# A change to a kernel

A Trainium2 kernel in raw Bass for eight cores. Each change is traced through the code before it is run; then its result is given, and at the end why.

## The inputs

From the reference program:

~~~python
D_MODEL = 1024
BATCH = 16
SEQ = 2048
DEPTH = 1
N_HEADS = 8
N_KV_HEADS = 2
HEAD_DIM = 64
Q_WIDTH = N_HEADS * HEAD_DIM
KV_WIDTH = N_KV_HEADS * HEAD_DIM
ROPE_THETA = 500000.0
ROT_FRACTION = 4
IDX_HEADS = 8
IDX_DIM = 64
IDXQ_WIDTH = IDX_HEADS * IDX_DIM
TOPK_MAX = 256
Q_BLOCK = 128
CONV_DIM = 512
CONV_WIDTH = 3
N_BRANCHES = 2
IN_SPLIT_SIZES = (Q_WIDTH, KV_WIDTH, KV_WIDTH, IDXQ_WIDTH, IDX_DIM, IDX_HEADS,
                  CONV_DIM, CONV_DIM, CONV_DIM, N_BRANCHES * D_MODEL)
IN_WIDTH = Q_WIDTH + 2 * KV_WIDTH + IDXQ_WIDTH + IDX_DIM + IDX_HEADS + 3 * CONV_DIM + N_BRANCHES * D_MODEL
N_GROUPS = 4
EXPERTS_PER_GROUP = 8
N_EXPERTS = N_GROUPS * EXPERTS_PER_GROUP
EXPERT_TOPK = 2
D_EXPERT = 512
EXPERT_BLOCK = 128
LN_EPS = 1e-5
DEEPNORM_ALPHA = (2 * DEPTH) ** 0.25
DEEPNORM_BETA = (8 * DEPTH) ** -0.25
def setup_inputs(seed: int = 0) -> dict:
    key = jax.random.key(seed)
    ks = jax.random.split(key, 20)
    nrm = jax.random.normal
    L = DEPTH
    v_lo = Q_WIDTH + KV_WIDTH
    v_hi = v_lo + KV_WIDTH
    w_in = nrm(ks[1], (L, D_MODEL, IN_WIDTH), jnp.float32) * D_MODEL ** -0.5
    w_in = w_in.at[:, :, v_lo:v_hi].multiply(DEEPNORM_BETA)
    return {
        "x": nrm(ks[0], (BATCH, SEQ, D_MODEL), jnp.float32),
        "w_in": w_in,
        "gate_bias": 0.01 * nrm(ks[2], (L, N_BRANCHES * D_MODEL), jnp.float32),
        "w_attn_up": nrm(ks[3], (L, Q_WIDTH, D_MODEL), jnp.float32) * Q_WIDTH ** -0.5 * DEEPNORM_BETA,
        "w_conv_up": nrm(ks[4], (L, CONV_DIM, D_MODEL), jnp.float32) * CONV_DIM ** -0.5 * DEEPNORM_BETA,
        "conv_w": nrm(ks[5], (L, CONV_WIDTH, CONV_DIM), jnp.float32) * CONV_WIDTH ** -0.5,
        "w_out": nrm(ks[6], (L, D_MODEL, D_MODEL), jnp.float32) * D_MODEL ** -0.5 * DEEPNORM_BETA,
        "ln1_g": 1.0 + 0.02 * nrm(ks[7], (L, D_MODEL), jnp.float32),
        "ln1_b": 0.02 * nrm(ks[8], (L, D_MODEL), jnp.float32),
        "router_group_w": nrm(ks[9], (L, D_MODEL, N_GROUPS), jnp.float32) * D_MODEL ** -0.5,
        "router_group_b": 0.01 * nrm(ks[10], (L, N_GROUPS), jnp.float32),
        "router_expert_w": nrm(ks[11], (L, N_GROUPS, D_MODEL, EXPERTS_PER_GROUP), jnp.float32) * D_MODEL ** -0.5,
        "router_expert_b": 0.01 * nrm(ks[12], (L, N_GROUPS, EXPERTS_PER_GROUP), jnp.float32),
        "w_gate_e": nrm(ks[13], (L, N_EXPERTS, D_MODEL, D_EXPERT), jnp.float32) * D_MODEL ** -0.5,
        "w_up_e": nrm(ks[14], (L, N_EXPERTS, D_MODEL, D_EXPERT), jnp.float32) * D_MODEL ** -0.5,
        "w_down_e": nrm(ks[15], (L, N_EXPERTS, D_EXPERT, D_MODEL), jnp.float32) * D_EXPERT ** -0.5 * DEEPNORM_BETA,
        "ln2_g": 1.0 + 0.02 * nrm(ks[16], (L, D_MODEL), jnp.float32),
        "ln2_b": 0.02 * nrm(ks[17], (L, D_MODEL), jnp.float32),
    }
~~~

## The kernel

This version passes the check below. Parts that the changes do not touch are left out, as marked.

~~~python
import numpy as np
import concourse.bass as bass
import concourse.mybir as mybir
from contextlib import ExitStack
from concourse.bass_utils import run_bass_kernel_spmd
F32 = mybir.dt.float32
BF16 = mybir.dt.bfloat16
I32 = mybir.dt.int32
ALU = mybir.AluOpType
AF = mybir.ActivationFunctionType
AXX = mybir.AxisListType.X
NCORES = 8
S = 2048
D = 1024
NT = 16
CAP = 384
NEXP = 32
ALPHA = 2.0 ** 0.25
LN_EPS = 1e-5
TOPK = 256
NEG = -1.0e30
NBF = 8
NH = 21
def bview(t, n=128):
    return t[:].bitcast(BF16).rearrange("p (c t) -> p c t", t=n)
def weave(parts):
    at = [0] * len(parts)
    for _ in range(sum(n for _, n in parts)):
        k = min((k for k in range(len(parts)) if at[k] < parts[k][1]), key=lambda k: ((at[k] + 1) / parts[k][1], k))
        next(parts[k][0])
        at[k] += 1
    for part, _ in parts:
        assert next(part, "end") == "end"
def stage(s, attn, index, search, mask, project):
    first, output, second = [], [], []
    if 0 <= s - 1 < 8:
        first.append((attn(s - 1), attn_len(s - 1)))
        output.append((mask(s - 1, True), 2))
    if 0 <= s < 8:
        first.append((search(s), search_len(s)))
        second.append((mask(s, False), len(mask_groups(s)) + 1))
    if 0 <= s + 2 < 8:
        first.append((project(s + 2), len(PROJECT)))
    if 0 <= s + 1 < 8:
        second.append((index(s + 1), len(index_steps(s + 1)) + 2))
    weave(first)
    weave(output)
    weave(second)
class Count:
    def __init__(self, sem):
        self.sem = sem
        self.n = 0
    def up(self):
        self.n += 1
        return self.sem, 1
class Turn:
    def __init__(self):
        self.n = 0
    def take(self):
        self.n += 1
        return (self.n - 1) % 2
def index_steps(q):
    out = []
    for j in range(4 * (q % 4), 4 * (q % 4) + 4):
        length = 128 * (j + 1)
        for n in range((length + 511) // 512):
            for cp in range(4):
                out.append((j, n, cp, min(512, length - n * 512)))
    return out
def index_base(q):
    return sum(len(index_steps(k)) for k in range(q))
def tile_base(t):
    return index_base(t // 4) + sum(1 for s in index_steps(t // 4) if s[0] < t % NT)
def attn_base(q):
    return sum(4 * (4 * (k % 4) + 4) for k in range(q))
def attn_len(q):
    return 4 * (4 * (q % 4) + 5)
def rounds(q):
    return 16 if q % 4 == 0 else 13
def rows_landed(t):
    return sum(48 if k >= NH else 32 for k in range(t % NBF, t + 1, NBF))
def searched(q, it):
    if q % 4 == 0:
        return [2, 3], []
    return ([0, 1], [2, 3]) if q % 4 == 1 or it % 2 == 1 else ([0, 1, 2], [3])
def sign_base(q):
    return sum(signs(k, rounds(k)) for k in range(q))
def signs(q, n):
    return sum(len(searched(q, it)[1]) for it in range(n))
def move_base(q):
    return sum(rounds(k) - 1 for k in range(q))
def mask_groups(q):
    out = []
    for jq in range(4):
        j = 4 * (q % 4) + jq
        out += [(jq, g0, min(8, j + 1 - g0)) for g0 in range(0, j + 1, 8)]
    return out
def mask_base(q):
    return sum(len(mask_groups(k)) for k in range(q))
def search_len(q):
    return 2 + 3 * rounds(q) + 1
PROJECT = (("X", 0), ("X", 1), ("Q", 0), ("K", 0), ("Q", 1), ("K", 1), ("X", 2), ("T", 0), ("Q", 2), ("K", 2), ("X", 3), ("T", 1),
           ("Q", 3), ("K", 3), ("T", 2), ("T", 3))
N_ATT = attn_base(8)
def build_program():
    nc = bass.Bass("TRN2", target_bir_lowering=False, dynamic_dma_scratch_size=4096)
    EI = "ExternalInput"
    x_d = nc.dram_tensor("x", [2, S, D], F32, kind=EI)
    wtm_d = nc.dram_tensor("w_tm", [D, 1352], F32, kind=EI)
    wfm_d = nc.dram_tensor("w_fm", [D, 3584], F32, kind=EI)
    cs_d = nc.dram_tensor("cs", [2, S, 8], F32, kind=EI)
    const_d = nc.dram_tensor("consts", [128, 320], F32, kind=EI)
    gb_d = nc.dram_tensor("gbias", [128, 16], F32, kind=EI)
    convw_d = nc.dram_tensor("convw", [128, 4, 3], F32, kind=EI)
    waup_d = nc.dram_tensor("w_aup", [512, D], F32, kind=EI)
    wcup_d = nc.dram_tensor("w_cup", [512, D], F32, kind=EI)
    wout_d = nc.dram_tensor("w_out", [D, D], F32, kind=EI)
    lnp_d = nc.dram_tensor("lnp", [4, D], F32, kind=EI)
    wr_d = nc.dram_tensor("w_r", [D, 36], F32, kind=EI)
    rb_d = nc.dram_tensor("b_r", [1, 36], F32, kind=EI)
    wg_d = nc.dram_tensor("w_gate", [NEXP, D, 512], F32, kind=EI)
    wu_d = nc.dram_tensor("w_up", [NEXP, D, 512], F32, kind=EI)
    wd_d = nc.dram_tensor("w_down", [NEXP, 512, D], F32, kind=EI)
    empty_d = nc.dram_tensor("empty_slots", [NEXP * CAP, 2], F32, kind=EI)
    rows_d = nc.dram_tensor("row_ids", [128, 32, 2, 2], F32, kind=EI)
    out_d = nc.dram_tensor("out", [2, S, D], F32, kind="ExternalOutput")
    attnT_d = nc.dram_tensor("attnT_scr", [128, 4, 2 * S], BF16, kind="Internal")
    xT_d = nc.dram_tensor("xT_scr", [8, 128, 8, 512], BF16, kind="Internal")
    h_d = nc.dram_tensor("h_scr", [2 * S, D], F32, kind="Internal")
    hbf_d = nc.dram_tensor("hbf_scr", [2 * S, D], BF16, kind="Internal")
    slot_d = nc.dram_tensor("slot_scr", [NEXP * CAP, 2], F32, kind="Internal")
    y_d = nc.dram_tensor("y_scr", [4 * S, D], F32, kind="Internal")
    wgc_d = nc.dram_tensor("wg_bf", [NEXP, D, 512], BF16, kind="Internal")
    wuc_d = nc.dram_tensor("wu_bf", [NEXP, D, 512], BF16, kind="Internal")
    wdc_d = nc.dram_tensor("wd_bf", [NEXP, 512, D], BF16, kind="Internal")
    wfmc_d = nc.dram_tensor("wfm_bf", [D, 3584], BF16, kind="Internal")
    waupc_d = nc.dram_tensor("waup_bf", [512, D], BF16, kind="Internal")
    wcupc_d = nc.dram_tensor("wcup_bf", [512, D], BF16, kind="Internal")
    woutc_d = nc.dram_tensor("wout_bf", [D, D], BF16, kind="Internal")
    def sem(name):
        return nc.alloc_semaphore(name=name)
    whole = ExitStack()
    def sbuf(frame, name, shape, dtype):
        return frame.enter_context(nc.sbuf_tensor("s_" + name, list(shape), dtype))
    def psum(name, cols):
        return whole.enter_context(nc.psum_tensor("p_" + name, [128, cols], F32))
    P01, P23 = psum("P01", 1024), psum("P23", 1024)
    P4, P5, P6, P7 = psum("P4", 512), psum("P5", 512), psum("P6", 512), psum("P7", 512)
    PAB = (P01, P23)
    R = (P4[:, 0:512], P5[:, 0:512], P6[:, 0:512])
    YB = (P4[:, 0:512], P5[:, 0:512], P7[:, 0:512])
    Q = (P01[:, 0:512], P01[:, 512:1024], P23[:, 0:512], P23[:, 512:1024])
# ... lines 153 to 157 left out
    gate_all = sbuf(whole, "gate_all", [128, 32, 2], F32)
    ident_f = consts[:, 0:128]
# ... lines 160 to 205 left out
    s_ini_dve = sem("dve_constants")
# ... lines 207 to 360 left out
    fm.close()
    s_xsb = [sem(f"slots_loaded{i}") for i in range(3)]
    s_wgb = [sem(f"wgate_loaded{i}") for i in range(3)]
    s_wub = [sem(f"wup_loaded{i}") for i in range(3)]
    s_wdb = [sem(f"wdown_loaded{i}") for i in range(3)]
    s_str = sem("slots_transposed")
    s_xsT = [sem("slotsT_copied_by_act"), sem("slotsT_copied_by_dve")]
    s_gu = sem("gate_up_product")
    s_sg = sem("silu_done")
    s_hid = sem("hidden_made")
    s_dn = sem("down_product")
    s_ylo = sem("y_low_copied")
    s_yhi = sem("y_high_copied")
    s_yst = [sem(f"y_stored{i}") for i in range(3)]
    ff = ExitStack()
    Y0 = [sbuf(ff, f"Y0_{i}", [128, D], F32) for i in range(NBF)]
    Y1 = [sbuf(ff, f"Y1_{i}", [128, D], F32) for i in range(NBF)]
    zz = [sbuf(ff, f"zz{i}", [128, D], F32) for i in range(NBF)]
    dgm = [sbuf(ff, f"dgm{i}", [128, 2, 128], F32) for i in range(4)]
    ident_a = sbuf(ff, "ident_a", [128, 128], F32)
    st6f = sbuf(ff, "st6f", [128, 4, 2, 6], F32)
    mvf = sbuf(ff, "mvf", [128, 4, 2], F32)
    sdf = sbuf(ff, "sdf", [128, 4], F32)
    rstdf = sbuf(ff, "rstdf", [128, 4], F32)
    epsb2 = sbuf(ff, "epsbb", [128, 1], F32)
    beside = sbuf(ff, "beside", [128, 6272], F32)
    hr = [sbuf(ff, f"hr{i}", [128, D], F32) for i in range(NH)]
    ln2g = sbuf(ff, "ln2g", [128, D], F32)
    ln2b = sbuf(ff, "ln2b", [128, D], F32)
    ff.close()
    s_hr = sem("first_h_loaded")
    s_Y = [sem(f"rows_loaded{i}") for i in range(NBF)]
    s_dgm = sem("gates_on_diagonal")
    s_zs = sem("rows_summed")
    s_zmv = sem("ln2_moments")
    s_zsd = sem("ln2_deviation")
    s_z1 = sem("ln2_gained")
    s_zb = sem("ln2_done")
    s_out = [sem(f"out_stored{i}") for i in range(NBF)]
    PZ = ((P01[:, 0:512], P01[:, 512:1024]), (P23[:, 0:512], P23[:, 512:1024]), (P4[:, 0:512], P5[:, 0:512]), (P6[:, 0:512], P7[:, 0:512]))
    def pe_program(pe):
        turn = Turn()
        emptied = [[], []]
        def take():
            u = turn.take()
            for signal, n in emptied[u]:
                pe.wait_ge(signal, n)
            return u
        def project(q):
            for what, tt in PROJECT:
                t = 4 * q + tt
                u = take()
                P = PAB[u]
# ... lines 414 to 437 left out
                else:
                    pe.wait_ge(s_ropeq, t + 1)
                    pe.wait_ge(s_kdup, t + 1)
                    if t == 0:
                        pe.wait_ge(s_ini_dve, 1)
                    q2 = qq[t % 2][:].rearrange("p h d -> p (h d)")
                    k2 = kk[t % 2][:].rearrange("p h r d -> p (h r d)")
# ... lines 445 to 451 left out
        def index(q):
# ... lines 453 to 456 left out
            def sum_heads(k):
                j, n, cp, N = steps[k]
                K = k0 + k
# ... lines 460 to 473 left out
            for k, (j, n, cp, N) in enumerate(steps):
                u = take()
                P = PAB[u]
# ... lines 477 to 488 left out
        def search(q):
            for _ in range(search_len(q)):
                yield
# ... lines 492 to 515 left out
        def attn(q):
# ... lines 517 to 520 left out
            def weigh_values(hp, i):
                E = e0 + hp * n_s + i
# ... lines 523 to 534 left out
            for hp in range(4):
                kvh = hp // 2
                for i in range(n_s):
                    off = max(0, i - 4 * c) * 128
                    u = take()
                    P = PAB[u]
# ... lines 541 to 609 left out
        def back_free(v):
            if v >= 3:
                of, at = (v - 3) // 16, (v - 3) % 16
                if at < 8:
                    pe.wait_ge(s_ys, 8 * of + at + 1)
                else:
                    pe.wait_ge(s_hT, 8 * of + at - 7)
        def mix(g, jj):
            if g == 0 and jj == 0:
                pe.wait_ge(s_wout, 16)
            if jj == 0:
                pe.wait_ge(s_mg, 8 * g + 8)
            for hf in range(2):
                v = 16 * g + 2 * jj + hf
                back_free(v)
                for dmc in range(8):
                    ins = pe.matmul(R[v % 3], lhsT=mergedT[:, dmc, jj * 128:(jj + 1) * 128],
                                    rhs=wout[:, dmc, hf * 512:(hf + 1) * 512], start=(dmc == 0), stop=(dmc == 7))
                ins.then_inc(s_mix, 1)
        def h_transpose(g, jj):
            t = 4 * g + jj
            pe.wait_ge(s_yb, t + 1)
            for hf in range(2):
                v = 16 * g + 8 + 2 * jj + hf
                back_free(v)
                for dc in range(4):
                    ins = pe.transpose(R[v % 3][:, dc * 128:(dc + 1) * 128], ys[jj][:, (4 * hf + dc) * 128:(4 * hf + dc + 1) * 128], ident_f)
                ins.then_inc(s_htr, 1)
        def route(g, jj):
            t = 4 * g + jj
            if t == 0:
                pe.wait_ge(s_bsm, 96)
            if jj == 0 and g > 0:
                pe.wait_ge(s_dst, g)
            pe.wait_ge(s_hT, 2 * t + 2)
            for dc in range(8):
                ins = pe.matmul(P7[:, jj * 64:jj * 64 + 36], lhsT=hT[:, dc, :], rhs=wr[:, dc, :], start=(dc == 0), stop=(dc == 7))
            ins.then_inc(s_rt, 1)
        def back(g, k):
            if k < 4:
                mix(g, k)
            if 7 <= k < 11:
                route(g, k - 7)
            if 6 <= k < 10:
                h_transpose(g, k - 6)
        def late(g, k):
            if k != 3:
                return
            pe.wait_ge(s_Mm, g + 1)
            for jj in range(4):
                dst = P7[:, 256 + jj * 32:256 + (jj + 1) * 32]
                for i in range(jj):
                    pe.matmul(dst, lhsT=ones_b[:], rhs=Mm4[:, i, :], start=(i == 0), stop=False)
                pe.matmul(dst, lhsT=tri_b[:], rhs=Mm4[:, jj, :], start=(jj == 0), stop=True)
            for jj in range(4):
                ins = pe.matmul(P7[:, 384:416], lhsT=ones_b[:], rhs=Mm4[:, jj, :], start=(jj == 0), stop=(jj == 3))
            ins.then_inc(s_rank, 1)
        def slots_transpose(ex, st):
            m = 3 * ex + st
            pe.wait_ge(s_xsb[ex % 3], 48 * (ex // 3 + 1))
            if m >= 1:
                before = m - 1
                pe.wait_ge(s_xsT[before % 3 == 1], before // 3 + 1 if before % 3 == 1 else 2 * (before // 3) + (before % 3) // 2 + 1)
            for dc in range(8):
                ins = pe.transpose(bview(P6)[:, dc, :], xsb[ex % 3][:, st, dc * 128:(dc + 1) * 128], ident_b[:])
            ins.then_inc(s_str, 1)
# ... lines 676 to 687 left out
                pe.matmul(pgu[:, 0:CAP], lhsT=wg_[:, dc, fc * 128:(fc + 1) * 128], rhs=xT_[:, dc, :], start=(dc == 0), stop=(dc == 7))
            for dc in range(8):
                ins = pe.matmul(pgu[:, 512:512 + CAP], lhsT=wu_[:, dc, fc * 128:(fc + 1) * 128], rhs=xT_[:, dc, :], start=(dc == 0), stop=(dc == 7))
            ins.then_inc(s_gu, 1)
        def down(ex):
            wd_, hid_ = wdb[ex % 3], hidT[ex % 2]
            pe.wait_ge(s_wdb[ex % 3], 16 * (ex // 3 + 1))
            pe.wait_ge(s_hid, 4 * ex + 4)
            for st in range(3):
                for hf in range(2):
                    u = 6 * ex + 2 * st + hf
                    if u >= 3:
                        pe.wait_ge((s_ylo, s_yhi)[(u - 3) % 2], (u - 3) // 2 + 1)
                    for fc in range(4):
                        ins = pe.matmul(YB[u % 3], lhsT=hid_[:, fc, st * 128:(st + 1) * 128], rhs=wd_[:, fc, hf * 512:(hf + 1) * 512],
                                        start=(fc == 0), stop=(fc == 3))
                    ins.then_inc(s_dn, 1)
        def combine(ti):
            if ti == 0:
                pe.wait_ge(s_hr, 16 * NH)
            pe.wait_ge(s_Y[ti % NBF], rows_landed(ti))
            pe.wait_ge(s_dgm, ti + 1)
            if ti == 0:
                pe.wait_ge(s_ini_dve, 7)
            if ti >= 4:
                pe.wait_ge(s_z1, 2 * (ti - 3))
            else:
                pe.wait_ge(s_ylo, 3 * NEXP)
                pe.wait_ge(s_yhi, 3 * NEXP)
            for hf in range(2):
                pe.matmul(PZ[ti % 4][hf], lhsT=ident_a[:], rhs=hr[ti % NH][:, hf * 512:(hf + 1) * 512], start=True, stop=False)
            for hf in range(2):
                pe.matmul(PZ[ti % 4][hf], lhsT=dgm[ti % 4][:, 0, :], rhs=Y0[ti % NBF][:, hf * 512:(hf + 1) * 512], start=False, stop=False)
                ins = pe.matmul(PZ[ti % 4][hf], lhsT=dgm[ti % 4][:, 1, :], rhs=Y1[ti % NBF][:, hf * 512:(hf + 1) * 512], start=False, stop=True)
            ins.then_inc(s_zs, 1)
        for s in range(-2, 9):
            stage(s, attn, index, search, mask, project)
        for k in range(12):
            front(0, k)
        for g in range(8):
            for k in range(12):
                if g + 1 < 8:
                    front(g + 1, k)
                back(g, k)
                if g > 0:
                    late(g - 1, k)
        for k in range(6):
            late(7, k)
        pe.wait_ge(s_dst, 8)
        pe.wait_ge(s_hT, 64)
        pe.wait_ge(s_slots, 16)
        pe.transpose(P6[:, 0:96], slots[:, :, 0], ident_f[0:96, 0:96])
        pe.transpose(P6[:, 128:224], slots[:, :, 1], ident_f[0:96, 0:96]).then_inc(s_slotT, 1)
        pe.wait_ge(s_row, 1)
        for st in range(3):
# ... lines 743 to 752 left out
        for ti in range(32):
            combine(ti)
    def act_program(act):
        turn = Turn()
        def project(q):
            for what, tt in PROJECT:
                t = 4 * q + tt
                P = PAB[turn.take()]
                if what == "X":
                    act.wait_ge(s_xtr, t + 1)
                    if t >= 2:
                        act.wait_ge(s_projk, t - 1)
                        act.wait_ge(s_xTst[t % 2], 16 * (t // 2))
                    act.activation(out=xTt[t % 2][:, 0:4, :], in_=P[:, 0:512].rearrange("p (c t) -> p c t", t=128), func=AF.Copy).then_inc(s_xTa, 1)
                elif what == "Q":
                    v16 = P[:].rearrange("p (h d) -> p h d", d=64)
# ... lines 769 to 772 left out
                    act.activation(out=rotq[t % 2][:], in_=v16[:, :, 0:16], func=AF.Copy)
                    act.activation(out=qq[t % 2][:, :, 16:64], in_=v16[:, :, 16:64], func=AF.Copy).then_inc(s_qcp, 1)
                elif what == "K":
                    act.wait_ge(s_projk, t + 1)
                    if t >= 1:
                        act.wait_ge(s_vwi, t)
                        act.wait_ge(s_kdup, t)
                    act.activation(out=kf[:], in_=P[:, 0:328], func=AF.Copy).then_inc(s_kcp, 1)
                else:
                    act.wait_ge(s_tr2, t + 1)
                    if tt == 0 and q >= 4:
                        act.wait_ge(s_aTst, 16 * (q - 3))
                    act.activation(out=feat_a[q % 4][:, :, tt * 128:(tt + 1) * 128], in_=bview(P)[:, 0:4, :], func=AF.Copy).then_inc(s_fta, 1)
                yield
        def index(q):
            k0 = index_base(q)
            steps = index_steps(q)
            def score_copy(k):
                j, n, cp, N = steps[k]
                if cp == 3:
                    act.wait_ge(s_mmd, k0 + k + 1)
                    if k == 3 and q >= 2:
                        act.wait_ge(s_mk, 4 * q - 4)
                    acc = (P5, P7)[(k0 + k) // 4 % 2]
                    act.activation(out=sc[q % 2][j % 4][:, n * 512:n * 512 + N], in_=acc[:, 0:N], func=AF.Copy).then_inc(s_sc, 1)
            for k, (j, n, cp, N) in enumerate(steps):
                K = k0 + k
                P = PAB[turn.take()]
# ... lines 801 to 812 left out
        def search(q):
# ... lines 814 to 817 left out
            for it in range(rounds(q)):
                by_act = searched(q, it)[1]
                for turn_i in range(3):
                    if turn_i < len(by_act):
                        jq = by_act[turn_i]
                        L = 128 * (4 * (q % 4) + jq + 1)
# ... lines 824 to 854 left out
        def attn(q):
# ... lines 856 to 858 left out
            for hp in range(4):
                for i in range(n_s):
                    P = PAB[turn.take()]
                    E = e0 + hp * n_s + i
# ... lines 863 to 870 left out
        def front(g, k):
# ... lines 872 to 883 left out
            if n >= 2:
                act.wait_ge(s_m1, n - 1)
            act.activation(out=gA2[dmc % 2][:], in_=Q[0], func=AF.Sigmoid, bias=gb[:, dmc:dmc + 1], scale=1.0).then_inc(s_gA, 1)
            act.wait_ge(s_gc, n + 1)
            if n >= 2:
                act.wait_ge(s_m2, n - 1)
            act.activation(out=gC2[dmc % 2][:], in_=Q[1], func=AF.Sigmoid, bias=gb[:, 8 + dmc:9 + dmc], scale=1.0).then_inc(s_gC, 1)
        def back(g, k):
            if k == 4:
                act.wait_ge(s_mv, g + 1)
                act.activation(out=sd4[:], in_=mvt[:, :, 1], func=AF.Sqrt, bias=epsb[:, 0:1], scale=1.0).then_inc(s_sd, 1)
            if 6 <= k < 10:
                jj = k - 6
# ... lines 897 to 900 left out
                act.activation(out=hbf[4 * (g % 2) + jj][:].rearrange("p (c q) -> p c q", c=8), in_=ys[jj][:].rearrange("p (q c) -> p c q", c=8),
                               func=AF.Copy).then_inc(s_hbf, 1)
                for hf in range(2):
                    v = 16 * g + 8 + 2 * jj + hf
                    act.wait_ge(s_htr, 2 * t + hf + 1)
                    if t > 0:
                        act.wait_ge(s_rt, t)
                    act.activation(out=hT[:, 4 * hf:4 * hf + 4, :], in_=R[v % 3].rearrange("p (c t) -> p c t", t=128), func=AF.Copy).then_inc(s_hT, 1)
        def late(g, k):
            if k == 0:
                act.wait_ge(s_gx, g + 1)
                act.activation(out=sh4[:], in_=sh4[:], func=AF.Exp).then_inc(s_gex, 1)
                act.wait_ge(s_edx, g + 1)
                act.activation(out=ed4[:], in_=ed4[:], func=AF.Exp).then_inc(s_eex, 1)
        def slots_copy(ex, st):
            m = 3 * ex + st
            act.wait_ge(s_str, m + 1)
            if ex >= 2:
                act.wait_ge(s_gu, 4 * (ex - 1))
            act.activation(out=xsT[ex % 2][:, :, st * 128:(st + 1) * 128], in_=bview(P6), func=AF.Copy).then_inc(s_xsT[0], 1)
        def gate(ex, fc):
            n = 4 * ex + fc
            act.wait_ge(s_gu, n + 1)
            if n >= 2:
                act.wait_ge(s_hid, n - 1)
            act.activation(out=sg[fc % 2][:], in_=PAB[n % 2][:, 0:CAP], func=AF.Silu).then_inc(s_sg, 1)
        def y_copy(ex):
            for st in range(3):
                n = 3 * ex + st
                act.wait_ge(s_dn, 2 * n + 1)
                if n >= 3:
                    act.wait_ge(s_yst[n % 3], 16 * (n // 3))
                act.activation(out=ysb[n % 3][:, 0:512], in_=YB[2 * n % 3], func=AF.Copy).then_inc(s_ylo, 1)
        for s in range(-2, 9):
            stage(s, attn, index, search, mask, project)
# ... lines 936 to 939 left out
                if g + 1 < 8:
                    front(g + 1, k)
                back(g, k)
                if g > 0:
                    late(g - 1, k)
        for k in range(6):
            late(7, k)
        slots_copy(0, 0)
        slots_copy(0, 2)
        gate(0, 0)
        for ex in range(NEXP):
            for fc in range(1, 4):
                if ex + 1 < NEXP and fc != 2:
                    slots_copy(ex + 1, fc - 1)
                gate(ex, fc)
            if ex + 1 < NEXP:
                gate(ex + 1, 0)
            y_copy(ex)
        act.wait_ge(s_ini_dve, 6)
        for pair in range(16):
            k = 2 * pair % 4
            act.wait_ge(s_zmv, 2 * pair + 2)
            act.activation(out=sdf[:, k:k + 2], in_=mvf[:, k:k + 2, 1], func=AF.Sqrt, bias=epsb2[:, 0:1], scale=1.0).then_inc(s_zsd, 1)
    def dve_program(dve):
        step = Count(s_dv)
        turn = Turn()
        def project(q):
            for what, tt in PROJECT:
                t = 4 * q + tt
                P = PAB[turn.take()]
                if what == "X":
                    dve.wait_ge(s_xtr, t + 1)
                    if t >= 2:
                        dve.wait_ge(s_projk, t - 1)
                        dve.wait_ge(s_xTst[t % 2], 16 * (t // 2))
                    dve.tensor_copy(out=xTt[t % 2][:, 4:8, :], in_=P[:, 512:1024].rearrange("p (c t) -> p c t", t=128)).then_inc(s_xTd, 1)
                elif what == "T":
                    dve.wait_ge(s_tr2, t + 1)
# ... lines 978 to 984 left out
        def index(q):
            k0 = index_base(q)
            steps = index_steps(q)
            def moments(k):
                j, n, cp, N = steps[k]
                w = min(512, 128 * j - 512 * n)
                if cp == 3 and j >= 2 and w > 0:
                    dve.wait_ge(s_sc, (k0 + k) // 4 + 1)
                    dve.bn_stats(out=bst[q % 2][:, j % 4, n, :], in_=sc[q % 2][j % 4][:, n * 512:n * 512 + w]).then_inc(*step.up())
            for k, (j, n, cp, N) in enumerate(steps):
                K = k0 + k
                P = PAB[turn.take()]
                if K % 2 == 1:
# ... lines 998 to 1000 left out
                    dve.tensor_scalar(out=rbuf[K % 3][:, :, 0:N], in0=P[:].rearrange("p (a n) -> p a n", a=2)[:, :, 0:N],
                                      scalar1=0.0, scalar2=None, op0=ALU.max).then_inc(s_relu_d, 1)
                if k >= 2:
                    moments(k - 2)
# ... lines 1005 to 1009 left out
        def search(q):
            c = q % 4
            n_it = rounds(q)
            def compare(it):
                dve.wait_ge(s_dv, step.n)
                dve.wait_ge(s_cnt, sign_base(q) + signs(q, it + 1))
                if it == 0:
                    dve.wait_ge(s_thr, q + 1)
                    dve.wait_ge(s_hs, q + 1)
                dve.tensor_tensor(out=g4[:], in0=cnt4[:], in1=thr8[:, it % 2, :], op=ALU.is_ge).then_inc(*step.up())
                dve.wait_ge(s_dv, step.n)
            def move(it):
                compare(it)
                dve.scalar_tensor_tensor(out=d8[:], in0=g4[:].unsqueeze(1).to_broadcast([128, 2, 4]), scalar=-0.5,
                                         in1=hs[:, it, :, :], op0=ALU.add, op1=ALU.mult).then_inc(*step.up())
                dve.wait_ge(s_dv, step.n)
                dve.tensor_tensor(out=st8[:], in0=st8[:], in1=d8[:], op=ALU.add).then_inc(s_st, 1)
            dve.wait_ge(s_dv, step.n)
            if q == 0:
                dve.wait_ge(s_ini_dve, 3)
            for jq in range(2 if c == 0 else 0, 4):
                nb = (4 * c + jq + 3) // 4
# ... lines 1032 to 1034 left out
            dve.wait_ge(s_mom, q + 1)
            dve.tensor_scalar(out=wd[:], in0=mv[:, :, 0], scalar1=-2.0 ** -17, scalar2=None, op0=ALU.mult).then_inc(*step.up())
            dve.wait_ge(s_dv, step.n)
            dve.scalar_tensor_tensor(out=am[:], in0=mv[:, :, 0], scalar=2.0 ** -17, in1=wd[:], op0=ALU.mult, op1=ALU.max).then_inc(*step.up())
# ... lines 1039 to 1052 left out
            for it in range(n_it):
# ... lines 1054 to 1056 left out
                for turn_i in range(3):
                    if turn_i < len(by_dve):
                        jq = by_dve[turn_i]
                        L = 128 * (4 * c + jq + 1)
# ... lines 1061 to 1078 left out
        def mask(q, output):
# ... lines 1080 to 1085 left out
            for jq, g0, ng in mask_groups(q):
                if g0 == 0:
                    L = 128 * (4 * c + jq + 1)
# ... lines 1089 to 1153 left out
        def residual(g, jj):
            dve.wait_ge(s_xs4[jj], 16 * (g + 1))
            for hf in range(2):
                v = 16 * g + 2 * jj + hf
                dve.wait_ge(s_mix, 8 * g + 2 * jj + hf + 1)
                dve.scalar_tensor_tensor(out=ys[jj][:, hf * 512:(hf + 1) * 512], in0=ys[jj][:, hf * 512:(hf + 1) * 512], scalar=ALPHA,
                                         in1=R[v % 3], op0=ALU.mult, op1=ALU.add).then_inc(s_ys, 1)
            for hf in range(2):
                dve.wait_ge(s_ys, 8 * g + 2 * jj + hf + 1)
                dve.bn_stats(out=st64[:, jj, hf, :], in_=ys[jj][:, hf * 512:(hf + 1) * 512]).then_inc(*step.up())
        def normalise(g, jj):
            t = 4 * g + jj
            dve.scalar_tensor_tensor(out=ys[jj][:], in0=ys[jj][:], scalar=mvt[:, jj, 0:1], in1=ln1g[:],
                                     op0=ALU.subtract, op1=ALU.mult).then_inc(s_y1, 1)
            dve.wait_ge(s_y1, t + 1)
            dve.scalar_tensor_tensor(out=ys[jj][:], in0=ys[jj][:], scalar=rstd4[:, jj:jj + 1], in1=ln1b[:],
                                     op0=ALU.mult, op1=ALU.add).then_inc(s_yb, 1)
# ... lines 1171 to 1187 left out
        def late(g, k):
            if k == 1:
                weigh(g)
            if k == 4:
                ranked(g)
# ... lines 1193 to 1254 left out
        def slots_copy(ex):
            m = 3 * ex + 1
            dve.wait_ge(s_str, m + 1)
            if ex >= 2:
                dve.wait_ge(s_gu, 4 * (ex - 1))
            dve.tensor_copy(out=xsT[ex % 2][:, :, 128:256], in_=bview(P6)).then_inc(s_xsT[1], 1)
        def hidden(ex, fc):
            n = 4 * ex + fc
            dve.wait_ge(s_sg, n + 1)
            if fc == 0 and ex >= 2:
                dve.wait_ge(s_dn, 6 * (ex - 1))
            dve.tensor_tensor(out=hidT[ex % 2][:, fc, :], in0=PAB[n % 2][:, 512:512 + CAP], in1=sg[fc % 2][:], op=ALU.mult).then_inc(s_hid, 1)
        def y_copy(ex):
            for st in range(3):
                n = 3 * ex + st
                dve.wait_ge(s_dn, 2 * n + 2)
                if n >= 3:
                    dve.wait_ge(s_yst[n % 3], 16 * (n // 3))
                dve.tensor_copy(out=ysb[n % 3][:, 512:1024], in_=YB[(2 * n + 1) % 3]).then_inc(s_yhi, 1)
        def combine(pair):
            tis = (2 * pair, 2 * pair + 1)
            for ti in tis:
                dve.wait_ge(s_zs, ti + 1)
                for hf in range(2):
                    dve.bn_stats(out=st6f[:, ti % 4, hf, :], in_=PZ[ti % 4][hf]).then_inc(*step.up())
            dve.wait_ge(s_dv, step.n)
            for ti in tis:
                dve.bn_aggr(out=mvf[:, ti % 4, :], in_=st6f[:, ti % 4, :, :].rearrange("p a s -> p (a s)")).then_inc(s_zmv, 1)
            k = tis[0] % 4
            dve.wait_ge(s_zmv, 2 * pair + 2)
            if pair == 0:
                dve.wait_ge(s_bsm, 128)
            for ti in tis:
                if ti >= NBF:
                    dve.wait_ge(s_out[ti % NBF], 16 * (ti // NBF))
                for hf in range(2):
                    dve.scalar_tensor_tensor(out=zz[ti % NBF][:, hf * 512:(hf + 1) * 512], in0=PZ[ti % 4][hf], scalar=mvf[:, ti % 4, 0:1],
                                             in1=ln2g[:, hf * 512:(hf + 1) * 512], op0=ALU.subtract, op1=ALU.mult).then_inc(s_z1, 1)
            dve.wait_ge(s_zsd, pair + 1)
            dve.reciprocal(out=rstdf[:, k:k + 2], in_=sdf[:, k:k + 2]).then_inc(*step.up())
            dve.wait_ge(s_dv, step.n)
            for ti in tis:
                dve.wait_ge(s_z1, 2 * ti + 2)
                dve.scalar_tensor_tensor(out=zz[ti % NBF][:], in0=zz[ti % NBF][:], scalar=rstdf[:, ti % 4:ti % 4 + 1],
                                         in1=ln2b[:], op0=ALU.mult, op1=ALU.add).then_inc(s_zb, 1)
        dve.wait_ge(s_const, 48)
        dve.tensor_copy(out=ident_b[:], in_=ident_f).then_inc(s_ini_dve, 1)
        dve.memset(ones_b[:], 1.0)
        dve.tensor_copy(out=tri_b[:], in_=tri).then_inc(s_ini_dve, 1)
        dve.memset(mv[:], 0.0)
        dve.memset(cnt4[:], 0.0).then_inc(s_ini_dve, 1)
        for s in range(-2, 9):
            stage(s, attn, index, search, mask, project)
        dve.wait_ge(s_aTc, 16)
        dve.memset(epsb[:], LN_EPS).then_inc(s_ini_dve, 1)
        dve.memset(base[:], 0.0).then_inc(s_ini_dve, 1)
        for k in range(12):
            front(0, k)
# ... lines 1313 to 1319 left out
        for k in range(6):
            late(7, k)
        dve.wait_ge(s_slotT, 1)
        dve.tensor_copy(out=x_row[:], in_=P6[:, 0:96])
        dve.tensor_copy(out=y_row[:], in_=P6[:, 128:224]).then_inc(s_row, 1)
        slots_copy(0)
        hidden(0, 0)
        for ex in range(NEXP):
            for fc in range(1, 4):
                if ex + 1 < NEXP and fc == 2:
                    slots_copy(ex + 1)
                hidden(ex, fc)
            if ex + 1 < NEXP:
                hidden(ex + 1, 0)
            y_copy(ex)
        for i in range(3):
            dve.wait_ge(s_yst[i], 16 * NEXP)
        dve.memset(epsb2[:], LN_EPS).then_inc(s_ini_dve, 1)
        dve.tensor_scalar(out=ident_a[:], in0=ident_f, scalar1=ALPHA, scalar2=None, op0=ALU.mult).then_inc(s_ini_dve, 1)
        for pair in range(16):
            combine(pair)
    def pool_program(pool):
        step = Count(s_pl)
        pieces = iter(range(3 * NEXP))
        last_x = pool.to_reg(2 * S - 1)
        last_y = pool.to_reg(4 * S - 1)
        def cast():
            ex, what = divmod(next(pieces), 3)
            src, dst = ((wg_d, wgc_d), (wu_d, wuc_d), (wd_d, wdc_d))[what]
            pool.dma_start(out=dst[ex], in_=src[ex]).then_inc(s_cast, 16)
        def slots_gather(ex):
            if ex >= 3:
                pool.wait_ge(s_str, 3 * (ex - 2))
            for st in range(3):
                n = 3 * ex + st
                pool.indirect_dma_start(out=xsb[ex % 3][:, st, :], out_offset=None, in_=hbf_d[:, :],
                                        in_offset=bass.IndirectOffsetOnAxis(ap=x_row[:, n:n + 1], axis=0),
                                        bounds_check=last_x, oob_is_err=False).then_inc(s_xsb[ex % 3], 16)
        def y_put(ex):
            for st in range(3):
                n = 3 * ex + st
                pool.wait_ge(s_ylo, n + 1)
                pool.wait_ge(s_yhi, n + 1)
                pool.indirect_dma_start(out=y_d[:, :], out_offset=bass.IndirectOffsetOnAxis(ap=y_row[:, n:n + 1], axis=0),
                                        in_=ysb[n % 3][:], in_offset=None, bounds_check=last_y, oob_is_err=False).then_inc(s_yst[n % 3], 16)
        def rotate(src, cosb, sinb, tmps, dst, s_done):
            t1, t2, t3, t4 = tmps
            x1, x2 = src[:, :, 0:8], src[:, :, 8:16]
            pool.tensor_tensor(out=t1[:], in0=x1, in1=cosb, op=ALU.mult)
            pool.tensor_tensor(out=t2[:], in0=x2, in1=sinb, op=ALU.mult)
            pool.tensor_tensor(out=t3[:], in0=x2, in1=cosb, op=ALU.mult)
            pool.tensor_tensor(out=t4[:], in0=x1, in1=sinb, op=ALU.mult).then_inc(*step.up())
            pool.wait_ge(s_pl, step.n)
            pool.tensor_tensor(out=dst[:, :, 0:8], in0=t1[:], in1=t2[:], op=ALU.subtract)
            pool.tensor_tensor(out=dst[:, :, 8:16], in0=t3[:], in1=t4[:], op=ALU.add).then_inc(s_done, 1)
        def project(q):
            b = q // 4
# ... lines 1377 to 1407 left out
            def mask_future(k):
                j, n, cp, N = steps[k]
                if cp == 3 and (n + 1) * 512 >= 128 * (j + 1):
                    pool.wait_ge(s_sc, (k0 + k) // 4 + 1)
                    t = sc[q % 2][j % 4][:, j * 128:(j + 1) * 128]
                    pool.affine_select(out=t, in_=t, pattern=[[-1, 128]], compare_op=ALU.is_ge, fill=NEG, base=0,
                                       channel_multiplier=1).then_inc(s_msk, 1)
# ... lines 1415 to 1435 left out
        def search(q):
            if q > 0:
                pool.wait_ge(s_mk, 4 * q - 3)
            for it in range(2):
                by_dve = searched(q, it)[0]
                for jq in range(4):
                    L = 128 * (4 * (q % 4) + jq + 1)
# ... lines 1443 to 1452 left out
        def mask(q, output):
            for _ in range(2 if output else len(mask_groups(q)) + 1):
                yield
# ... lines 1456 to 1468 left out
        def front(g, k):
# ... lines 1470 to 1479 left out
            if k >= 4:
# ... lines 1481 to 1484 left out
                if dmc == 0 and g > 0:
                    pool.wait_ge(s_mix, 8 * g)
                pool.tensor_tensor(out=mergedT[:, dmc, :], in0=m12[dmc % 2][:], in1=m22[dmc % 2][:], op=ALU.add).then_inc(s_mg, 1)
        def back(g, k):
            pass
        def late(g, k):
# ... lines 1491 to 1501 left out
            for ti in range(4 * g, 4 * g + 4):
                for k_i in range(2):
                    pool.indirect_dma_start(out=slot_d[:, :], out_offset=bass.IndirectOffsetOnAxis(ap=dest_all[:, ti, k_i:k_i + 1], axis=0),
                                            in_=row_id[:, ti, k_i, :], in_offset=None).then_inc(s_scat, 16)
        pool.dma_start(out=wtm[:], in_=wtm_d.ap().rearrange("(c p) n -> p c n", p=128)).then_inc(s_wtm, 16)
        pool.memset(negb[:], -30000.0)
# ... lines 1508 to 1518 left out
                    front(g + 1, k)
                back(g, k)
                if g > 0:
                    late(g - 1, k)
        for k in range(6):
            late(7, k)
        pool.wait_ge(s_row, 1)
        pool.wait_ge(s_pl, step.n)
        for i in range(4):
            pool.wait_ge(s_hst[i], 32 * 8)
        slots_gather(0)
        slots_gather(1)
        for ex in range(NEXP):
            if ex + 2 < NEXP:
                slots_gather(ex + 2)
            y_put(ex)
        for i in range(3):
            pool.wait_ge(s_yst[i], 16 * NEXP)
        for ti in range(32):
            if ti >= 4:
                pool.wait_ge(s_zs, ti - 3)
            for k_i in range(2):
                ins = pool.tensor_scalar(out=dgm[ti % 4][:, k_i, :], in0=ident_f, scalar1=gate_all[:, ti, k_i:k_i + 1], scalar2=0.0,
                                         op0=ALU.mult, op1=ALU.add)
            ins.then_inc(s_dgm, 1)
    def sp_program(sp):
        def x_load(t):
            if t >= 2:
                sp.wait_ge(s_xtr, t - 1)
            sp.dma_start(out=xst[t % 2][:], in_=x_d[t // NT, (t % NT) * 128:(t % NT + 1) * 128, :]).then_inc(s_xst[t % 2], 16)
        def xT_store(t):
            sp.wait_ge(s_xTa, t + 1)
            sp.wait_ge(s_xTd, t + 1)
            sp.dma_start(out=xT_d[t // 4, :, :, (t % 4) * 128:(t % 4 + 1) * 128], in_=xTt[t % 2][:]).then_inc(s_xTst[t % 2], 16)
        def attn_store(q):
            sp.wait_ge(s_aTc, 2 * q + 2)
            sp.dma_start(out=attnT_d[:, :, q * 512:(q + 1) * 512], in_=feat_a[q % 4][:]).then_inc(s_aTst, 16)
        def rows_load(g, jj):
            if g > 0:
                sp.wait_ge(s_hst[jj], 32 * g)
                sp.wait_ge(s_hbf, 4 * (g - 1) + jj + 1)
                sp.wait_ge(s_htr, 8 * (g - 1) + 2 * jj + 2)
            sp.dma_start(out=ys[jj][:], in_=x_d[g // 4, (g % 4) * 512 + jj * 128:(g % 4) * 512 + (jj + 1) * 128, :]).then_inc(s_xs4[jj], 16)
        def front(g, k):
            if k == 0:
                if g > 0:
                    sp.wait_ge(s_ua, 8 * g)
                sp.dma_start(out=aTc[:], in_=attnT_d[:, :, g * 512:(g + 1) * 512]).then_inc(s_aT, 16)
                if g + 1 < 8:
                    if g > 0:
                        sp.wait_ge(s_gc, 8 * g)
                    sp.dma_start(out=xTc[(g + 1) % 2][:], in_=xT_d[g + 1]).then_inc(s_xTc[(g + 1) % 2], 16)
            if g == 0 and k < 4:
                rows_load(0, k)
        def back(g, k):
            if 6 <= k < 10:
                ti = 4 * g + k - 6
                sp.wait_ge(s_yb, ti + 1)
                sp.dma_start(out=h_d[ti * 128:(ti + 1) * 128, :], in_=ys[k - 6][:]).then_inc(s_hst[k - 6], 16)
                sp.wait_ge(s_hbf, ti + 1)
                sp.dma_start(out=hbf_d[ti * 128:(ti + 1) * 128, :], in_=hbf[4 * (g % 2) + k - 6][:]).then_inc(s_hst[k - 6], 16)
            if k >= 8 and g + 1 < 8:
                rows_load(g + 1, k - 8)
        def weights_load(ex):
            if ex >= 3:
                sp.wait_ge(s_gu, 4 * (ex - 2))
            sp.dma_start(out=wgb[ex % 3][:], in_=wgc_d[ex].rearrange("(p c) n -> p c n", p=128)).then_inc(s_wgb[ex % 3], 16)
            sp.dma_start(out=wub[ex % 3][:], in_=wuc_d[ex].rearrange("(p c) n -> p c n", p=128)).then_inc(s_wub[ex % 3], 16)
            if ex >= 3:
                sp.wait_ge(s_dn, 6 * (ex - 2))
            sp.dma_start(out=wdb[ex % 3][:], in_=wdc_d[ex].rearrange("(c p) n -> p c n", p=128)).then_inc(s_wdb[ex % 3], 16)
        def rows_of_tile(ti):
            if ti >= NBF:
                sp.wait_ge(s_zs, ti - NBF + 1)
            if ti >= NH:
                sp.dma_start(out=hr[ti % NH][:], in_=h_d[ti * 128:(ti + 1) * 128, :]).then_inc(s_Y[ti % NBF], 16)
            for k_i, dst in ((0, Y0), (1, Y1)):
                sp.dma_start(out=dst[ti % NBF][:], in_=y_d[(32 * k_i + ti) * 128:(32 * k_i + ti + 1) * 128, :]).then_inc(s_Y[ti % NBF], 16)
        def h_load(ti):
            sp.dma_start(out=hr[ti][:], in_=h_d[ti * 128:(ti + 1) * 128, :]).then_inc(s_hr, 16)
        sp.dma_start(out=consts[:], in_=const_d.ap()).then_inc(s_const, 16)
        for a in range(2):
# ... lines 1601 to 1657 left out
        for ti in range(4):
# ... lines 1659 to 1676 left out
def _rope_tables():
    half = 8
    inv_freq = (np.float32(500000.0) ** (-(np.arange(half, dtype=np.float32) / np.float32(half)))).astype(np.float32)
    ang = (np.arange(S, dtype=np.float32)[:, None] * inv_freq[None, :]).astype(np.float32)
    return np.stack([np.cos(ang), np.sin(ang)]).astype(np.float32)
# ... lines 1682 to 1694 left out
def _row_ids():
    r = np.zeros((128, 32, 2, 2), np.float32)
    r += (np.arange(32) * 128)[None, :, None, None] + np.arange(128)[:, None, None, None]
    r[:, :, 1, 1] += 2 * S
    return r
# ... lines 1700 to 1719 left out
def kernel(**inputs):
    in_maps = prep_inputs(**inputs)
    nc = build_program()
    res = run_bass_kernel_spmd(nc, in_maps, core_ids=list(range(NCORES)))
    return np.concatenate([np.asarray(r["out"], dtype=np.float32) for r in res.results], axis=0)
~~~

## The check

Each version is built for the chip and then run in the instruction-level simulator with its race detector on. The run must end, and the outputs must be finite and agree with the reference within bounds. A version can fail by a data race, a semaphore race, a deadlock, NaN or inf, wrong values, a read of memory that it has not written, or a refusal by the build. The simulator fills memory that was never written with NaN and refuses most reads of bytes that still belong to an earlier tile.

## Change 1, to the kernel above

~~~diff
--- before.py
+++ after.py
@@ -376,8 +376,7 @@
     Y0 = [sbuf(ff, f"Y0_{i}", [128, D], F32) for i in range(NBF)]
     Y1 = [sbuf(ff, f"Y1_{i}", [128, D], F32) for i in range(NBF)]
     zz = [sbuf(ff, f"zz{i}", [128, D], F32) for i in range(NBF)]
-    dgm = [sbuf(ff, f"dgm{i}", [128, 2, 128], F32) for i in range(4)]
-    ident_a = sbuf(ff, "ident_a", [128, 128], F32)
+    dgm = [sbuf(ff, f"dgm{i}", [128, 128], F32) for i in range(4)]
     st6f = sbuf(ff, "st6f", [128, 4, 2, 6], F32)
     mvf = sbuf(ff, "mvf", [128, 4, 2], F32)
     sdf = sbuf(ff, "sdf", [128, 4], F32)
@@ -390,7 +389,9 @@
     ff.close()
     s_hr = sem("first_h_loaded")
     s_Y = [sem(f"rows_loaded{i}") for i in range(NBF)]
-    s_dgm = sem("gates_on_diagonal")
+    s_g0 = sem("first_result_gated")
+    s_hg = sem("h_added")
+    s_dgm = sem("second_gate_on_diagonal")
     s_zs = sem("rows_summed")
     s_zmv = sem("ln2_moments")
     s_zsd = sem("ln2_deviation")
@@ -703,22 +704,18 @@
                                         start=(fc == 0), stop=(fc == 3))
                     ins.then_inc(s_dn, 1)
         def combine(ti):
-            if ti == 0:
-                pe.wait_ge(s_hr, 16 * NH)
             pe.wait_ge(s_Y[ti % NBF], rows_landed(ti))
             pe.wait_ge(s_dgm, ti + 1)
-            if ti == 0:
-                pe.wait_ge(s_ini_dve, 7)
             if ti >= 4:
                 pe.wait_ge(s_z1, 2 * (ti - 3))
             else:
                 pe.wait_ge(s_ylo, 3 * NEXP)
                 pe.wait_ge(s_yhi, 3 * NEXP)
             for hf in range(2):
-                pe.matmul(PZ[ti % 4][hf], lhsT=ident_a[:], rhs=hr[ti % NH][:, hf * 512:(hf + 1) * 512], start=True, stop=False)
+                pe.matmul(PZ[ti % 4][hf], lhsT=dgm[ti % 4][:], rhs=Y1[ti % NBF][:, hf * 512:(hf + 1) * 512], start=True, stop=False)
+            pe.wait_ge(s_hg, ti + 1)
             for hf in range(2):
-                pe.matmul(PZ[ti % 4][hf], lhsT=dgm[ti % 4][:, 0, :], rhs=Y0[ti % NBF][:, hf * 512:(hf + 1) * 512], start=False, stop=False)
-                ins = pe.matmul(PZ[ti % 4][hf], lhsT=dgm[ti % 4][:, 1, :], rhs=Y1[ti % NBF][:, hf * 512:(hf + 1) * 512], start=False, stop=True)
+                ins = pe.matmul(PZ[ti % 4][hf], lhsT=ident_f, rhs=Y0[ti % NBF][:, hf * 512:(hf + 1) * 512], start=False, stop=True)
             ins.then_inc(s_zs, 1)
         for s in range(-2, 9):
             stage(s, attn, index, search, mask, project)
@@ -956,7 +953,13 @@
                 gate(ex + 1, 0)
             y_copy(ex)
         act.wait_ge(s_ini_dve, 6)
-        for pair in range(16):
+        for pair in range(-2, 16):
+            for ti in (2 * pair + 4, 2 * pair + 5):
+                if ti < 32:
+                    act.wait_ge(s_Y[ti % NBF], rows_landed(ti))
+                    act.activation(out=Y0[ti % NBF][:], in_=Y0[ti % NBF][:], func=AF.Copy, scale=gate_all[:, ti, 0:1]).then_inc(s_g0, 1)
+            if pair < 0:
+                continue
             k = 2 * pair % 4
             act.wait_ge(s_zmv, 2 * pair + 2)
             act.activation(out=sdf[:, k:k + 2], in_=mvf[:, k:k + 2, 1], func=AF.Sqrt, bias=epsb2[:, 0:1], scale=1.0).then_inc(s_zsd, 1)
@@ -1335,7 +1338,6 @@
         for i in range(3):
             dve.wait_ge(s_yst[i], 16 * NEXP)
         dve.memset(epsb2[:], LN_EPS).then_inc(s_ini_dve, 1)
-        dve.tensor_scalar(out=ident_a[:], in0=ident_f, scalar1=ALPHA, scalar2=None, op0=ALU.mult).then_inc(s_ini_dve, 1)
         for pair in range(16):
             combine(pair)
     def pool_program(pool):
@@ -1534,13 +1536,15 @@
             y_put(ex)
         for i in range(3):
             pool.wait_ge(s_yst[i], 16 * NEXP)
+        pool.wait_ge(s_hr, 16 * NH)
         for ti in range(32):
             if ti >= 4:
                 pool.wait_ge(s_zs, ti - 3)
-            for k_i in range(2):
-                ins = pool.tensor_scalar(out=dgm[ti % 4][:, k_i, :], in0=ident_f, scalar1=gate_all[:, ti, k_i:k_i + 1], scalar2=0.0,
-                                         op0=ALU.mult, op1=ALU.add)
-            ins.then_inc(s_dgm, 1)
+            pool.tensor_scalar(out=dgm[ti % 4][:], in0=ident_f, scalar1=gate_all[:, ti, 1:2], scalar2=0.0,
+                               op0=ALU.mult, op1=ALU.add).then_inc(s_dgm, 1)
+            pool.wait_ge(s_g0, ti + 1)
+            pool.scalar_tensor_tensor(out=Y0[ti % NBF][:], in0=hr[ti % NH][:], scalar=ALPHA, in1=Y0[ti % NBF][:],
+                                      op0=ALU.mult, op1=ALU.add).then_inc(s_hg, 1)
     def sp_program(sp):
         def x_load(t):
             if t >= 2:
~~~

### Trace

1. The hunks, in diff order.
 - `dgm` becomes `[128, 128]` F32, four copies, and `ident_a` goes. `beside`, `hr`, `ln2g` and `ln2b`, declared after them, are untouched.
 - Semaphores `s_g0` and `s_hg` are added. `s_dgm` keeps its place.
 - PE `combine` drops the `s_hr` and `s_ini_dve` 7 waits. It multiplies `dgm` by Y1 with `start=True`, waits `s_hg`, then multiplies `ident_f` by Y0 with `stop=True`.
 - ACT scales Y0 in place by `gate_all[:, ti, 0:1]`, from `pair = -2`.
 - DVE loses the `ident_a` write.
 - Pool waits `s_hr`, builds one diagonal per tile, waits `s_g0`, and writes ALPHA*hr + Y0 into Y0.

2. Arithmetic. ACT gives g0*Y0 and Pool gives ALPHA*h + g0*Y0. PE sums g1*Y1 with identity times that. This is the old sum. Each `PZ` half is a whole bank whose group is one `start=True` matmul followed by one `start=False` matmul. The other half's start lands in another bank, so no written-bits are cleared in between.

3. Removed waits. The `s_ini_dve` increments now are 1 (`ident_b`), 2 (`tri_b`), 3 (`cnt4`), 4 (`epsb`), 5 (`base`) and 6 (`epsb2`). ACT waits for 6, and the only wait for 7 went with its producer. PE reads `ident_f` from `consts`, which it already read for earlier transposes. The `s_hr` wait moved to Pool, now the only reader of `hr`.

4. Is Y0 ordered along its chain? For tile 0, SP loads it. ACT waits `s_Y[0]` at 32 and writes, giving `s_g0` = 1. Pool waits for 1 and writes, giving `s_hg` = 1. PE waits for 1 and reads, giving `s_zs` = 1. Load 8 into slot 0 waits `s_zs` 1, so it follows all of these. For tile 21, `rows_landed(21)` sums tiles 5, 13 and 21, or 32+32+48 = 112. ACT's wait thus covers the reload of `hr[0]`, and Pool inherits that through `s_g0` = 22. The reload itself waits `s_zs` 14, past Pool's read of old `hr[0]` for tile 0. The last tile, 31, needs `s_g0` = 32, and ACT issues it in pair 14. The data path is closed.

5. Do the new waits form a cycle among the compute engines? ACT in pair p needs tiles 2p+4 and 2p+5 loaded before `s_zsd` p+1. At p = 2 it needs tiles 8 and 9, whose loads wait `s_zs` 1 and 2. PE gives those with no need of pair 2. At p = 13 it needs 30 and 31, loads waiting for 23 and 24, which again lie behind. Pool waits `s_zs` ti-3 and PE waits `s_z1` 2*(ti-3), both of earlier tiles, and Pool waits `s_g0` ti+1, ACT's write of the same tile. One part stays open: the SP loop interleaving `rows_of_tile` with the output stores is left out. If load 2p+5 were queued behind the store of tile 2p, ACT would block it. The printed lines do not decide this.

6. Are the operands legal? The ACT scale is a [128,1] pointer, which the Trainium skill's ScalarE page allows. The Pool instruction touches SBUF only, and every core works on its own partitions, with semaphores between producer and consumer. `gate_all` is made before the expert loop. ACT's wait for `s_ini_dve` 6 comes after the DVE's whole expert phase and after its `s_yst` waits. The exact lines that write `gate_all` are left out.

7. Now the addresses. `ff` opens right after `fm.close()`, so its buffers lie over the expert buffers. Next to `hr`, `beside` is declared and never used in any printed line. What does it do? It is a spacer that pushes `hr`, `ln2g` and `ln2b` past the expert frame, so that `h_load`, which has no wait of its own, can land early. Its size was not altered while the declarations in front of it shrank: 4*512 bytes of `dgm` plus 512 of `ident_a`, 2560 bytes per partition.

8. Offset of `hr[0]` in the frame before the change: Y0, Y1 and zz take 3*32768 = 98304; `dgm` 4096; `ident_a` 512; `st6f` 192; `mvf` 32; `sdf`, `rstdf` and `epsb2` 36 bare or 96 if each is padded to 32; `beside` 25088. That makes 128260 to 128320. After the change it is 125700 to 125760.

9. Extent of the expert frame, from how the printed lines use it. The allocations themselves are left out, so shapes are inferred.
 - `xsb`: 3 * 3*1024*2 = 18432.
 - `wgb`, `wub`, `wdb`: 3 each of 8192, 73728.
 - `xsT`: 2 * 8*384*2 = 12288.
 - `hidT`: 2 * 4*384*2 = 6144.
 - `ysb`: 3 * 4096 = 12288, since the scatter target `y_d` is F32.
 - `sg`: 2 * 1536 = 3072 as F32, or 1536 as BF16.
 - `x_row`, `y_row`: 2 * 384 = 768.
 - `slots`: 128*2 floats per partition, 1024, if it lives here.

 The sum is 127744 with F32 `sg` and `slots`, under the old 128260 and about 2000 above the new 125760. Without `slots` it is 126720, still above. Only with BF16 `sg` and no `slots` does it fall to 125184, below the new start.

10. What does an overlap do? The head of `hr[0]` would lie over the last expert buffers, such as `ysb`, `y_row` or `x_row`. These are in use until the final `y_put`. `h_load(0)` is a DMA with no semaphore for the end of the experts, and Pool's new `s_hr` wait orders only the read. If the loads are issued during the expert loop, as the spacer and the separate `s_hr` imply, the DMA write and the expert accesses are unordered on the same bytes. The issue point is left out.

11. The front of the frame: Y0, Y1 and zz keep their offsets. `dgm` and the small statistics still lie under expert buffers, but Pool writes `dgm` after all `s_yst` waits and the DVE writes `epsb2` after the same waits. ACT's first write is to Y0, after its load. The danger is confined to the shifted `hr`.

12. Weighing. The dataflow, counts and PSUM groups close. The shift of `hr` by 2560 bytes, against about 500 bytes of margin in the likely layout, is the strongest fault. It would be met as an unordered DMA write against an expert buffer, before the new combine code even starts. A hang through SP order is a lesser possibility, met later. The forecast is a data race, held back by the unseen allocations.

Verdict before the run: it fails with a data race (chance of passing: 22 in 100).

### Result

The version was refused by the build.

~~~text
ValueError: I-29114: Engine Pool is invalid for TensorScalarPtr instruction. Must be DVE. A scalar_tensor_tensor runs only on the Vector engine (DVE), and the compiler refuses the program. Use nc.vector.scalar_tensor_tensor
  line 1726, in kernel: nc = build_program()
  line 1677, in build_program: block.gpsimd(pool_program)
  line 1546, in pool_program: pool.scalar_tensor_tensor(out=Y0[ti % NBF][:], in0=hr[ti % NH][:], scalar=ALPHA, in1=Y0[ti % NBF][:],
~~~

## Trying a fix

The build refuses `pool.scalar_tensor_tensor`, which writes ALPHA*hr + Y0, at line 1546 of `pool_program`. Its instruction, TensorScalarPtr, may run only on the DVE. The change brought the call in. Step 6 checked memory and partitions but not whether Pool has the instruction. All other printed `scalar_tensor_tensor` calls are on `dve`. A repair can supply the same sum from Pool instructions that the passing kernel already uses, `tensor_scalar` and `tensor_tensor`. Pool can scale `hr` in place after its `s_g0` wait, signal through `step`, wait for `s_pl`, and add `hr` to Y0. Each loaded `hr` is used for one tile, so ALPHA is applied once. This keeps four matmuls per tile and leaves the DVE without the added work.

~~~diff
--- before.py
+++ after.py
@@ -1544,6 +1544,8 @@
                                op0=ALU.mult, op1=ALU.add).then_inc(s_dgm, 1)
             pool.wait_ge(s_g0, ti + 1)
-            pool.scalar_tensor_tensor(out=Y0[ti % NBF][:], in0=hr[ti % NH][:], scalar=ALPHA, in1=Y0[ti % NBF][:],
-                                      op0=ALU.mult, op1=ALU.add).then_inc(s_hg, 1)
+            pool.tensor_scalar(out=hr[ti % NH][:], in0=hr[ti % NH][:], scalar1=ALPHA, scalar2=0.0,
+                               op0=ALU.mult, op1=ALU.add).then_inc(*step.up())
+            pool.wait_ge(s_pl, step.n)
+            pool.tensor_tensor(out=Y0[ti % NBF][:], in0=hr[ti % NH][:], in1=Y0[ti % NBF][:], op=ALU.add).then_inc(s_hg, 1)
     def sp_program(sp):
         def x_load(t):
~~~

Both instructions have printed precedents on Pool, so the refusal should go. The new in-place write of `hr[0]` for tile 0 precedes `s_hg` 1 and `s_zs` 1, and the reload for tile 21 waits for `s_zs` 14. `s_pl` gains 32 counts in Pool's own order. No buffer grows. The larger risk is the one of steps 7 to 10: `hr` still starts 2560 bytes lower, and an early `h_load` may race with an expert buffer. Chance of passing: 42 in 100.

The patched version failed with a data race.

~~~text
RaceCondition: Single-core race (core 0)
WRITE(s_hr0) without proper synchronization with prior op READ(s_slots) which is PE instruction #9953, but this WRITE is only synchronized with PE instructions through #9952. The current op is SDMA packets on HWDGE queue of SP (qSPDynamicHW) engines 0,1,2,3,4,5,6,7,8,9,10,11,12,13,14,15 (#213 on engine 0).
Prior Instruction I-12595 :  PE Matmult out=[dt.float32@p_P6_set:[[512, 128], [1, 96]]] in=[dt.float32@s_consts_set:[[320, 96], [1, 96]], dt.float32@s_slots_set:[[256, 96], [2, 128]]] start_tensor_calc=True stop_tensor_calc=True is_transpose=True tile_size=(128, 128) tile_position=(0, 0) 
[cut]
~~~

### A second try, on top of the first

The refusal is gone, and the placement fault that it hid now shows. The message pairs the DMA write of `s_hr0` on SP's queue with PE #9953, a read of `s_slots`; the write is ordered only through #9952. The output columns at the start of `P6` and the step-2 input match `pe.transpose(P6[:, 0:96], slots[:, :, 0], ...)`. The rest is cut. `h_load` has no wait, so only addresses keep it off `slots`. The change shrank four `dgm` buffers by 512 bytes each and removed the 512 bytes of `ident_a`: 2560 bytes in front of `hr`. A repair can restore that distance. Adding 640 F32 elements to `beside` makes 6912 and puts `hr`, `ln2g` and `ln2b` back; a wait before `h_load` would delay the early load instead.

~~~diff
--- before.py
+++ after.py
@@ -383,5 +383,5 @@
     rstdf = sbuf(ff, "rstdf", [128, 4], F32)
     epsb2 = sbuf(ff, "epsbb", [128, 1], F32)
-    beside = sbuf(ff, "beside", [128, 6272], F32)
+    beside = sbuf(ff, "beside", [128, 6912], F32)
     hr = [sbuf(ff, f"hr{i}", [128, D], F32) for i in range(NH)]
     ln2g = sbuf(ff, "ln2g", [128, D], F32)
~~~

The 2560 bytes added equal those removed, and all three sizes are multiples of 32, so the `hr` starts and the frame's end are those of the passing kernel under either padding of step 8. The total cannot exceed the old one. `st6f` through `epsb2` sit lower, but they are written after the `s_yst` waits. What remains is the left-out order of SP's loads and output stores, step 5's possible hang, and the unproved new Y0 chain. Chance of passing: 82 in 100.

The patched version passed the check.

The version with both patches passed in the simulator; it was not run on a chip. The patches remove both faults: the refused Pool call and the shifted `hr`. The sum stays on Pool at the price of a second instruction and an `s_pl` wait per tile. The second cause says "`h_load` has no wait"; its printed body has none of its own, but the message shows SP ordered through #9952. That "only addresses" separate it from `slots` thus leans on left-out lines.

## Why change 1 failed

The first fault is decided by a rule of the build: `scalar_tensor_tensor` belongs to the Vector engine alone. The passing kernel kept to it, and its printed Pool compute calls are `tensor_tensor`, `tensor_scalar`, `affine_select` and `memset`. The build stopped there, so no later property of that version was examined.

The first try's run then showed the second fault. A DMA write needs an order after earlier reads of the bytes it covers. This holds for SBUF bytes that a later frame takes over, whatever the two buffers are called. Before the change, the spacer `beside` and the buffers in front of it kept `hr[0]` clear of `slots`, whose read is PE #9953, one past the last PE instruction that the write is ordered behind. The change took away 2560 bytes in front of `hr` and moved `hr[0]` onto `slots`; the second patch puts back exactly those bytes. The allocation of `slots` is left out, so the overlap itself is known from the message and not from printed addresses.

On a chip. The build refuses this version, so no program exists and nothing reaches a chip.

The trace in hindsight. Step 6 went wrong. It asked "Are the operands legal?" and answered for Pool that the instruction "touches SBUF only". That checks memory and assumes that the instruction exists on that engine. In the kernel before the change, no printed `scalar_tensor_tensor` begins with `pool.`.

Steps 7 to 10 found a real fault, the 2560-byte shift, but a build refusal precedes any race, so step 12 ranked it too early. The run after the first try bears out the overlap. Its partner was `slots`, which step 9 had counted only "if it lives here", and the access was PE's read before the expert loop. Step 10 named `ysb`, `y_row` or `x_row` as examples and said that they are in use until the final `y_put`. That is true of `ysb` and `y_row` but not of `x_row`, which in the printed code only `slots_gather` reads, for the last time before `y_put(29)`.

Step 5's possible hang through SP's order did not occur in the patched version, which ran to its end.

Step 4 also has a slip that does not bear on the result: tile 31 is 2*pair + 5 for pair 13, so ACT issues it in pair 13, as step 5 has it, and not in pair 14.

To carry over. When a change moves arithmetic to another engine, check first that this engine has the instruction, not only that it can reach the operands' memory; and when it shrinks buffers in front of others, check that those behind do not move onto bytes with accesses that nothing orders before their first write. Growing a spacer by the same bytes keeps the old addresses; a wait before that write is the other way.
